# A change to a kernel

A Trainium2 kernel in Tile for eight cores. Each change is traced through the code before it is run; then its result is given, and at the end why.

## The inputs

From the reference program:

~~~python
D_MODEL = 1024
BATCH = 1
SEQ = 256
DEPTH = 2
HEAD_DIM = 64
D_MIX = D_MODEL
N_HEADS_TOTAL = D_MIX // HEAD_DIM
N_HEADS_DIL = N_HEADS_TOTAL // 2
N_LRU_BLOCKS = N_HEADS_TOTAL // 4
N_HEADS_SB = N_HEADS_TOTAL // 4
W_DIL = N_HEADS_DIL * HEAD_DIM
W_LRU = N_LRU_BLOCKS * HEAD_DIM
W_SB = N_HEADS_SB * HEAD_DIM
D_IN = 4 * W_DIL + 2 * W_LRU + 4 * W_SB
ROPE_DIM = HEAD_DIM // 4
ROPE_THETA = 500000.0
DILATED_PATTERNS = ((128, 1), (512, 4), (2048, 16))
CONV_WIDTH = 4
LRU_C = 8.0
Q_BLOCK = 128
EPS = 1e-6
kernel_name = 'hybrid_dilated_rglru_stickbreaking'
_drawn_inputs = setup_float32
def setup_float32(seed: int = 0) -> dict:
    key = jax.random.key(0)
    ks = jax.random.split(key, 13)
    f32 = jnp.float32
    x = jax.random.normal(ks[0], (BATCH, SEQ, D_MODEL), f32)
    norm_gain = 1.0 + 0.02 * jax.random.normal(ks[1], (DEPTH, D_MODEL), f32)
    w_in = jax.random.normal(ks[2], (DEPTH, D_MODEL, D_IN), f32) * D_MODEL ** -0.5
    conv_w = jax.random.normal(ks[3], (DEPTH, CONV_WIDTH, W_LRU), f32) * CONV_WIDTH ** -0.5
    conv_b = 0.01 * jax.random.normal(ks[4], (DEPTH, W_LRU), f32)
    gate_a_w = jax.random.normal(ks[5], (DEPTH, N_LRU_BLOCKS, HEAD_DIM, HEAD_DIM), f32) * HEAD_DIM ** -0.5
    gate_a_b = 0.01 * jax.random.normal(ks[6], (DEPTH, N_LRU_BLOCKS, HEAD_DIM), f32)
    gate_x_w = jax.random.normal(ks[7], (DEPTH, N_LRU_BLOCKS, HEAD_DIM, HEAD_DIM), f32) * HEAD_DIM ** -0.5
    gate_x_b = 0.01 * jax.random.normal(ks[8], (DEPTH, N_LRU_BLOCKS, HEAD_DIM), f32)
    u = jax.random.uniform(ks[9], (DEPTH, W_LRU), f32, minval=0.9, maxval=0.999)
    a0 = u ** (1.0 / LRU_C)
    lru_lambda = jnp.log(a0) - jnp.log1p(-a0)
    w_out = jax.random.normal(ks[10], (DEPTH, D_MIX, D_MODEL), f32) * D_MIX ** -0.5
    final_gain = 1.0 + 0.02 * jax.random.normal(ks[11], (D_MODEL,), f32)
    return {'x': x, 'norm_gain': norm_gain, 'w_in': w_in, 'conv_w': conv_w, 'conv_b': conv_b,
            'gate_a_w': gate_a_w, 'gate_a_b': gate_a_b, 'gate_x_w': gate_x_w, 'gate_x_b': gate_x_b,
            'lru_lambda': lru_lambda, 'w_out': w_out, 'final_gain': final_gain}
def setup_float32(seed=0):
    import zlib
    import numpy as np
    out = dict(_drawn_inputs(seed))
    spreads = {}
    factors = {'norm_gain': 4.688,
     'conv_b': 3.54,
     'gate_a_b': 29.979,
     'gate_x_b': 26.581,
     'final_gain': 8.008}
    for name, (base, spread) in spreads.items():
        noise = np.random.default_rng([zlib.crc32(name.encode()), seed]).standard_normal(out[name].shape)
        drawn = base * np.exp(spread * noise) if base else spread * noise
        out[name] = __import__('jax').numpy.asarray(drawn.astype(out[name].dtype))
    for name, factor in factors.items():
        out[name] = (out[name] * factor).astype(out[name].dtype)
    return out
def setup_inputs():
    return {k: jnp.asarray(v).astype(jnp.bfloat16) for k, v in setup_float32(0).items()}
~~~

## The kernel

This version passes the check below.

~~~python
import numpy as np
import ml_dtypes
from concourse import mybir
import concourse.bass as bass
BF = mybir.dt.bfloat16
F32 = mybir.dt.float32
HF = mybir.dt.float16
AF = mybir.ActivationFunctionType
ALU = mybir.AluOpType
AX = mybir.AxisListType
ET = mybir.EngineType
NEG = -30000.0
EPS = 1e-6
LOW = -43.0
A0, B0, L0, G0, V0, NC = 0, 128, 256, 384, 512, 608
CORES = ("core_a", "core_b", "hbm")
PAIR = ("core_a", "core_b")
GROUPS = [list(range(8))]
def input_shard_spec():
    return {
        "w_out": (None, None, CORES),
        "conv_w": (None, None, PAIR),
        "conv_b": (None, PAIR),
        "gate_a_w": (None, PAIR, None, "hbm"),
        "gate_a_b": (None, PAIR, "hbm"),
        "gate_x_w": (None, PAIR, None, "hbm"),
        "gate_x_b": (None, PAIR, "hbm"),
        "lru_lambda": (None, CORES),
        "final_gain": (CORES,),
    }
def _tables():
    bf = ml_dtypes.bfloat16
    q = np.arange(128)[:, None]
    k = np.arange(128)[None, :]
    def logc(delta):
        c = ((delta >= 0) & (delta <= 128)).astype(np.float64)
        c += (delta >= 0) & (delta % 4 == 0)
        c += (delta >= 0) & (delta % 16 == 0)
        v = np.where(c > 0, np.log(np.maximum(c, 1)), NEG)
        return v
    cb = np.stack([logc(q - k), logc(128 + q - k), logc(q - k)], axis=1).astype(np.float16)
    pos = np.arange(256, dtype=np.float64)
    inv = 500000.0 ** (-np.arange(0, 16, 2, dtype=np.float64) / 16)
    ang = inv[:, None] * pos[None, :]
    s = 8.0 ** -0.5
    c16 = np.concatenate([np.cos(ang), np.cos(ang)], 0) * s
    s16 = np.concatenate([-np.sin(ang), np.sin(ang)], 0) * s
    rope = np.concatenate([c16, s16], 0).astype(np.float32)
    sel = np.zeros((8, 64, 32))
    for r in range(8):
        for j in range(32):
            sel[r, (r % 2) * 32 + j, j] = 1.0
    return cb, rope, sel.astype(bf)
def flat(ap):
    return ap.rearrange("p a b -> p (a b)")
def kernel(tc, ins, outs):
    nc = tc.nc
    out = outs[0]
    x_d, w_d, wo_d = ins["x"], ins["w_in"], ins["w_out"]
    cb_np, rope_np, sel_np = _tables()
    cb_d = nc.inline_tensor(cb_np, name="cb")
    rope_d = nc.inline_tensor(rope_np, name="rope")
    sel_d = nc.inline_tensor(sel_np, name="sel")
    V, S, P, T = nc.vector, nc.scalar, nc.gpsimd, nc.tensor
    with tc.sbuf_pool(name="sb", bufs=1) as sb, tc.psum_pool(name="ps", bufs=1) as ps, \
            nc.allow_non_contiguous_dma(reason="small parameter loads"), \
            tc.manual_schedule(engines={ET.PE, ET.Activation, ET.DVE, ET.SP, ET.Pool}):
        def tl(shape, dt, name):
            return sb.tile(shape, dt, name=name)
        def pt(shape, tag, dt=F32):
            return ps.tile(shape, dt, tag=tag, name=tag)
        xn = tl([128, 2, 1024], BF, "xn")
        ng = tl([8, 128], BF, "ng")
        gw = tl([64, 2, 96], BF, "gw")
        gbr = tl([1, 2, 64], BF, "gbr")
        cw = tl([64, 2, 4], BF, "cw")
        cvb = tl([64, 2], BF, "cvb")
        lam = tl([32, 2], BF, "lam")
        nc.sync.dma_start(out=xn[:, 0, :], in_=x_d[0, 0:128, :])
        nc.scalar.dma_start(out=xn[:, 1, :], in_=x_d[0, 128:256, :])
        nc.scalar.dma_start(out=ng[:], in_=ins["norm_gain"][0, :].rearrange("(k p) -> k p", p=128))
        S.preload_act_table_set("natural_log_exp_and_others")
        pid = nc.sync.partition_id()
        pair = pid >> 1
        w = [tl([128, 8, NC], BF, f"w{l}") for l in range(2)]
        wo = [tl([128, 8, 128], BF, f"wo{l}") for l in range(2)]
        def wload(l, c0, n, src):
            nc.sync.dma_start(
                out=w[l][:, :, c0:c0 + n],
                in_=w_d[l].rearrange("(k p) e -> p k e", p=128)[:, :, bass.ds(src, n)])
        def wload_qk(l):
            wload(l, A0, 64, pid * 64)
            wload(l, B0, 64, pid * 64 + 512)
        def wload_gates(l):
            wload(l, G0, 64, pid * 64 + 1536)
            wload(l, G0 + 64, 32, pid * 32 + 2304)
            wload(l, G0 + 96, 32, pid * 32 + 3328)
        def wload_v(l):
            wload(l, V0 + 64, 32, pid * 32 + 3072)
            wload(l, V0, 64, pid * 64 + 1024)
        def wload_x(l):
            wload(l, L0, 64, pair * 64 + 2048)
        def wload_qs(l):
            wload(l, A0 + 64, 64, pair * 64 + 2560)
        def wload_ks(l):
            wload(l, B0 + 64, 64, pair * 64 + 2816)
        def woload(l):
            nc.sync.dma_start(out=wo[l][0:64, :, :], in_=wo_d[l, 0:512, :].rearrange("(r p) e -> p r e", p=64))
            nc.sync.dma_start(out=wo[l][64:96, :, :], in_=wo_d[l, 512:768, :].rearrange("(r p) e -> p r e", p=32))
            nc.sync.dma_start(out=wo[l][96:128, :, :], in_=wo_d[l, 768:1024, :].rearrange("(r p) e -> p r e", p=32))
        xs_nat = tl([128, 2, 128], BF, "xs_nat")
        hgb = tl([128, 1], BF, "hgb")
        wload_qk(0)
        nc.sync.dma_start(out=gw[:, 0, 64:96], in_=sel_d[bass.ds(pid, 1), :, :].rearrange("a i o -> i (a o)"))
        wload_x(0)
        wload_qs(0)
        wload_ks(0)
        wload_gates(0)
        wload_v(0)
        nc.sync.dma_start(out=xs_nat[:], in_=x_d[0].rearrange("(t p) d -> p t d", p=128)[:, :, bass.ds(pid * 128, 128)])
        nc.sync.dma_start(out=hgb[:], in_=ins["norm_gain"][1, bass.ds(pid * 128, 128)].rearrange("(p a) -> p a", a=1))
        woload(0)
        wload_x(1)
        wload_qk(1)
        wload_qs(1)
        wload_gates(1)
        def prep_rot(l, c):
            dst = L0 + (64 if c == A0 else 96)
            P.tensor_copy(w[l][:, :, dst:dst + 8], w[l][:, :, c + 8:c + 16])
            P.tensor_copy(w[l][:, :, dst + 8:dst + 16], w[l][:, :, c:c + 8])
        zer = tl([128, 256], HF, "zer")
        V.memset(zer[:], 0.0)
        for l in range(2):
            V.memset(w[l][:, :, L0 + 80:L0 + 96], 0.0)
            V.memset(w[l][:, :, L0 + 112:L0 + 128], 0.0)
        gen = tl([128, 8, 128], HF, "gen")
        V.memset(gen[:, 0, :], 0.0)
        P.affine_select(out=gen[:, 0, :], in_=gen[:, 0, :], pattern=[[-1, 128]], base=0, channel_multiplier=1, compare_op=ALU.not_equal, fill=1.0)
        rope = tl([128, 2, 256], F32, "rope")
        V.memset(rope[:, 0, :], 8.0 ** -0.5)
        V.memset(rope[:, 1, :], 0.0)
        P.dma_start(out=gw[:, :, 0:32], in_=ins["gate_a_w"][:, 0, :, :].rearrange("l i o -> i l o"))
        P.dma_start(out=gw[:, :, 32:64], in_=ins["gate_x_w"][:, 0, :, :].rearrange("l i o -> i l o"))
        P.dma_start(out=cw[:], in_=ins["conv_w"][:, :, :].rearrange("l w c -> c l w"))
        P.dma_start(out=rope[0:16, 0, :], in_=rope_d[0:16, :])
        P.dma_start(out=rope[64:80, 1, :], in_=rope_d[16:32, :])
        P.dma_start(out=lam[:], in_=ins["lru_lambda"][:, :].rearrange("l c -> c l"))
        P.dma_start(out=cvb[:], in_=ins["conv_b"][:, :].rearrange("l c -> c l"))
        prep_rot(0, A0)
        P.dma_start(out=gbr[:, :, 0:32], in_=ins["gate_a_b"][:, 0, :].unsqueeze(0))
        P.dma_start(out=gbr[:, :, 32:64], in_=ins["gate_x_b"][:, 0, :].unsqueeze(0))
        prep_rot(0, B0)
        cb = tl([128, 3, 128], HF, "cbt")
        P.dma_start(out=cb[:], in_=cb_d[:, :, :])
        V.memset(gen[:, 1:4, :], 0.0)
        for i in (1, 3):
            P.affine_select(out=gen[:, i, :], in_=gen[:, i, :], pattern=[[1, 128]], base=0, channel_multiplier=-1, compare_op=ALU.is_gt, fill=NEG)
        V.memset(gen[:, 4, :], -1.0)
        P.affine_select(out=gen[:, 4, :], in_=gen[:, 4, :], pattern=[[-1, 128]], base=0, channel_multiplier=1, compare_op=ALU.is_ge, fill=0.0)
        V.memset(gen[:, 5, :], -1.0)
        V.memset(gen[:, 6:8, :], 0.0)
        shc = flat(gen[:, 6:8, :])
        P.affine_select(out=shc, in_=shc, pattern=[[-1, 256]], base=1, channel_multiplier=1, compare_op=ALU.not_equal, fill=1.0)
        ident, zmask, tri, mones = gen[:, 0, :], gen[:, 1:4, :], gen[:, 4, :], gen[:, 5, :]
        fg = tl([128, 128], BF, "fg")
        P.dma_start(out=fg[:], in_=ins["final_gain"][:].partition_broadcast(128))
        onesr = tl([128, 128], HF, "onesr")
        V.memset(onesr[:], 1.0)
        onec = tl([128, 1], BF, "onec")
        V.memset(onec[:], 1.0 / 1024)
        epst = tl([128, 1], F32, "epst")
        V.memset(epst[:], EPS)
        xl = [tl([65, 259], HF, f"xl{l}") for l in range(2)]
        wc = [tl([65, 4, 96], BF, f"wc{l}") for l in range(2)]
        for l in range(2):
            V.memset(xl[l][0:64, 0:3], 0.0)
            V.memset(xl[l][64:65, :], 1.0)
            V.memset(wc[l][64:65, :, :], 0.0)
        dmy = pt([128, 256], "D")
        def dummy(n):
            for _ in range(n):
                T.matmul(dmy[:], zer[:, 0:128], zer[:], start=True, stop=True)
        def prep_conv(l, eng):
            if l == 1:
                eng.tensor_copy(gw[:, 1, 64:96], gw[:, 0, 64:96])
            for j in range(4):
                eng.tensor_scalar(wc[l][0:64, j, :], gw[:, l, :], cwf[:, l, j:j + 1], None, ALU.mult)
        dummy(18)
        cwf = tl([64, 2, 4], F32, "cwf")
        hgain = tl([128, 1], F32, "hgain")
        lamf = tl([32, 2], F32, "lamf")
        le = tl([32, 2], F32, "le")
        lsl = tl([32, 2], F32, "lsl")
        ss = tl([128, 3], F32, "ss")
        junk = tl([128, 1024], BF, "junk")
        junk2 = tl([128, 1024], BF, "junk2")
        S.activation(junk[:], xn[:, 0, :], AF.Square, accum_out=ss[:, 0:1])
        V.scalar_tensor_tensor(junk2[:, 0:512], xn[:, 1, 0:512], 1.0, xn[:, 1, 0:512], ALU.mult, ALU.mult, accum_out=ss[:, 1:2])
        S.activation(junk2[:, 512:1024], xn[:, 1, 512:1024], AF.Square, accum_out=ss[:, 2:3])
        V.tensor_tensor(ss[:, 1:2], ss[:, 1:2], ss[:, 2:3], ALU.add)
        rs = tl([128, 2], F32, "rs")
        dr = tl([128, 2, 128], HF, "dr")
        S.activation(rs[:], ss[:, 0:2], AF.Ln, scale=1.0 / 1024, bias=epst[:])
        S.activation(rs[:], rs[:], AF.Exp, scale=-0.5)
        ngp = pt([128, 8], "m")
        ngT = tl([128, 8], F32, "ngT")
        T.matmul(ngp[:], ng[:], gen[0:8, 0, 0:8], start=True, stop=True)
        V.tensor_copy(ngT[:], ngp[:])
        for t in range(2):
            V.tensor_scalar(dr[:, t, :], ident, rs[:, t:t + 1], None, ALU.mult)
        V.tensor_copy(cwf[:], cw[:])
        dummy(2)
        hT = tl([128, 8, 256], HF, "hT")
        def trans(k):
            tp = pt([128, 256], ("tp1", "Z", "B", "A", "m", "G")[k % 6])
            for t in range(2):
                T.matmul(tp[:, t * 128:(t + 1) * 128], xn[:, t, k * 128:(k + 1) * 128], dr[:, t, :], start=(t == 0), stop=(t == 1))
            if k % 2 == 0:
                V.tensor_scalar(hT[:, k, :], tp[:], ngT[:, k:k + 1], None, ALU.mult)
            else:
                S.mul(hT[:, k, :], tp[:], ngT[:, k:k + 1])
        def prep_bias(l):
            bp = pt([1, 96], "m")
            T.matmul(bp[:], cvb[:, l:l + 1], gw[:, l, :], start=True, stop=True)
            V.tensor_tensor(wc[l][64:65, 3, 0:64], bp[:, 0:64], gbr[:, l, :], ALU.add)
            V.tensor_copy(wc[l][64:65, 3, 64:96], bp[:, 64:96])
        prep_conv(1, P)
        prep_rot(1, A0)
        prep_rot(1, B0)
        yall = [tl([128, 8, 256], HF, f"yall{l}") for l in range(2)]
        hall = tl([128, 8, 256], BF, "hall")
        hg = tl([128, 256], BF, "hg")
        sqo = tl([128, 256], BF, "sqo")
        ssp = tl([128, 2], F32, "ssp")
        ssall = tl([128, 8, 2], F32, "ssall")
        hown = tl([128, 256], BF, "hown")
        for l in range(2):
            W = w[l]
            h = hT if l == 0 else hall
            def mm(p, c0, n, k):
                T.matmul(p, W[:, k, c0:c0 + n], h[:, k, :], start=(k == 0), stop=(k == 7))
            def projT(tag, c0, n):
                p = pt([128, 256], tag)
                for k in range(8):
                    mm(p[0:n, :], c0, n, k)
                return p
            gs = tl([128, 256], F32, f"gs{l}")
            eg = tl([128, 256], F32, f"eg{l}")
            sg = tl([128, 256], F32, f"sg{l}")
            eri = tl([64, 256], F32, f"eri{l}")
            Cr, Sr, rbc, rtok = rope[:, 0, :], rope[:, 1, :], None, None
            if l == 0:
                pL = pt([128, 256], "L")
                for k in range(8):
                    trans(k)
                    if k >= 6:
                        mm(pL[:], L0, 128, k - 6)
                for k in range(2, 8):
                    mm(pL[:], L0, 128, k)
                prep_conv(0, V)
                S.copy(xl[l][0:64, 3:259], pL[0:64, :])
                prep_bias(0)
                V.tensor_copy(rope[96:112, 1, :], rope[64:80, 1, :])
                V.tensor_copy(lamf[:], lam[:])
                S.activation(le[:], lamf[:], AF.Abs)
                S.activation(le[:], le[:], AF.Exp, scale=-1.0)
                S.activation(le[:], le[:], AF.Ln, bias=1.0)
                V.tensor_scalar(lamf[:], lamf[:], 0.0, 8.0, ALU.min, ALU.mult)
                V.scalar_tensor_tensor(lsl[:], le[:], -8.0, lamf[:], ALU.mult, ALU.add)
            else:
                ssr = tl([128, 2], F32, "ssr")
                V.tensor_reduce(ssr[:], ssall[:].rearrange("p r t -> p t r"), AX.X, ALU.add)
                rtok = tl([128, 2], F32, "rtok")
                S.activation(rtok[:], ssr[:], AF.Ln, bias=epst[:])
                S.activation(rtok[:], rtok[:], AF.Exp, scale=-0.5)
                dr2 = tl([128, 2, 128], HF, "dr2")
                rp = pt([128, 256], "Z")
                pL = pt([128, 256], "L")
                for k in range(3):
                    mm(pL[:], L0, 128, k)
                for t in range(2):
                    V.tensor_scalar(dr2[:, t, :], ident, rtok[:, t:t + 1], None, ALU.mult)
                    T.matmul(rp[:, t * 128:(t + 1) * 128], onesr[:], dr2[:, t, :], start=(t == 0), stop=(t == 1))
                for k in range(3, 8):
                    mm(pL[:], L0, 128, k)
                pG = pt([128, 256], "G")
                for k in range(4):
                    mm(pG[:], G0, 128, k)
                rbc = tl([128, 256], F32, "rbc")
                S.copy(rbc[:], rp[:])
                crt = tl([128, 2, 256], F32, "crt")
                V.tensor_tensor(xl[l][0:64, 3:259], pL[0:64, :], rbc[0:64, :], ALU.mult)
                P.tensor_tensor(crt[:, 1, :], rope[:, 1, :], rbc[:], ALU.mult)
                Cr, Sr = crt[:, 0, :], crt[:, 1, :]
            def gates_in():
                if l == 0:
                    S.copy(gs[:], pG[:])
                else:
                    V.tensor_tensor(gs[:], pG[:], rbc[:], ALU.mult)
                V.tensor_scalar(eg[:], gs[:], LOW, None, ALU.max)
                S.activation(eg[:], eg[:], AF.Exp, scale=-1.0)
            qT = tl([128, 256], HF, f"qT{l}")
            kT = tl([128, 256], HF, f"kT{l}")
            if l == 0:
                pA = projT("A", A0, 128)
            pg = pt([96, 256], "m")
            for j in range(4):
                T.matmul(pg[:], wc[l][:, j, :], xl[l][:, j:j + 256], start=(j == 0), stop=(j == 3))
            V.tensor_scalar(eri[:], pg[0:64, :], LOW, None, ALU.max)
            S.activation(eri[:], eri[:], AF.Exp, scale=-1.0)
            S.activation(eri[:], eri[:], AF.Ln, bias=1.0)
            S.activation(eri[:], eri[:], AF.Exp, scale=-1.0)
            if l == 1:
                for k in range(4, 8):
                    mm(pG[:], G0, 128, k)
                gates_in()
                V.tensor_tensor(crt[:, 0, :], rope[:, 0, :], rbc[:], ALU.mult)
                pA = projT("A", A0, 128)
            V.tensor_tensor(qT[:], pA[:], Cr, ALU.mult)
            pB = projT("B", B0, 128)
            if l == 0:
                pG = projT("G", G0, 128)
            pR = pL
            la = tl([128, 4, 256], F32, f"la{l}")
            a, ix, m, hl = (la[64:96, i, :] for i in range(4))
            S.activation(a, eri[0:32, :], AF.Exp, scale=lsl[:, l:l + 1])
            P.tensor_tensor(m, a, a, ALU.mult)
            if l == 1:
                S.activation(eg[:], eg[:], AF.Ln, bias=1.0)
                S.activation(eg[:], eg[:], AF.Exp, scale=-1.0)
                P.tensor_tensor(sg[:], gs[:], eg[:], ALU.mult)
            tqk = tl([32, 2, 256], HF, f"tqk{l}")
            V.tensor_tensor(tqk[:, 0, :], pR[64:96, :], Sr[64:96, :], ALU.mult)
            V.tensor_tensor(tqk[:, 1, :], pR[96:128, :], Sr[96:128, :], ALU.mult)
            V.tensor_tensor(qT[0:32, :], qT[0:32, :], tqk[:, 0, :], ALU.add)
            V.tensor_tensor(ix, pg[64:96, :], eri[32:64, :], ALU.mult)
            V.tensor_tensor(kT[:], pB[:], Cr, ALU.mult)
            V.tensor_tensor(kT[0:32, :], kT[0:32, :], tqk[:, 1, :], ALU.add)
            pZ = pt([128, 3, 128], "Z")
            T.matmul(flat(pZ[:]), ident, flat(zmask), start=True, stop=False)
            pS = pt([128, 3, 128], "A")
            T.matmul(flat(pS[:]), ident, flat(cb[:]), start=True, stop=False)
            pW = pt([128, 3, 128], "L")
            T.matmul(flat(pW[:]), ident, flat(zmask), start=True, stop=False)
            T.matmul(flat(pZ[:, 0:2, :]), kT[64:128, 0:128], qT[64:128, :], start=False, stop=False)
            T.matmul(pZ[:, 2, :], kT[64:128, 128:256], qT[64:128, 128:256], start=False, stop=True)
            T.matmul(pS[:, 0, :], qT[0:64, 0:128], kT[0:64, 0:128], start=False, stop=False)
            T.matmul(flat(pS[:, 1:3, :]), qT[0:64, 128:256], kT[0:64, :], start=False, stop=True)
            ez = tl([128, 3, 128], F32, f"ez{l}")
            V.tensor_scalar(ez[:], pZ[:], -LOW, None, ALU.min)
            S.activation(ez[:], ez[:], AF.Exp)
            S.activation(ez[:], ez[:], AF.Ln, bias=1.0)
            S.activation(m, m, AF.Ln, scale=-0.9999999, bias=1.0)
            nm = tl([128, 2], F32, f"nm{l}")
            V.tensor_reduce(nm[:, 0:1], pS[:, 0, :], AX.X, ALU.max, negate=True)
            V.tensor_reduce(nm[:, 1:2], flat(pS[:, 1:3, :]), AX.X, ALU.max, negate=True)
            pe = tl([128, 3, 128], HF, f"pe{l}")
            sm = tl([128, 2], F32, f"sm{l}")
            S.activation(pe[:, 0, :], pS[:, 0, :], AF.Exp, bias=nm[:, 0:1], accum_out=sm[:, 0:1])
            S.activation(flat(pe[:, 1:3, :]), flat(pS[:, 1:3, :]), AF.Exp, bias=nm[:, 1:2], accum_out=sm[:, 1:2])
            S.activation(m, m, AF.Exp, scale=0.5)
            P.tensor_tensor(ix, ix, m, ALU.mult)
            pv = pt([128, 2, 96], "tp1")
            for t in range(2):
                for k in range(8):
                    T.matmul(pv[:, t, :], h[:, k, t * 128:(t + 1) * 128], W[:, k, V0:V0 + 96], start=(k == 0), stop=(k == 7))
            dummy(4)
            sp = tl([128, 3, 128], HF, f"sp{l}")
            V.scalar_tensor_tensor(sp[:], pZ[:], 30000.0, ez[:], ALU.min, ALU.max)
            v = tl([128, 2, 96], HF, f"v{l}")
            if l == 0:
                V.tensor_copy(v[:], pv[:])
            else:
                for t in range(2):
                    V.tensor_scalar(v[:, t, :], pv[:, t, :], rtok[:, t:t + 1], None, ALU.mult)
            T.matmul(flat(pW[:]), tri, flat(sp[:]), start=False, stop=False)
            T.matmul(pW[:, 1, :], mones, sp[:, 2, :], start=False, stop=True)
            dummy(2)
            stick = tl([128, 3, 128], HF, f"stick{l}")
            S.activation(stick[:], pW[:], AF.Exp)
            if l == 0:
                gates_in()
                S.activation(eg[:], eg[:], AF.Ln, bias=1.0)
            rsm = tl([128, 2], F32, f"rsm{l}")
            dg = tl([128, 2, 128], HF, f"dg{l}")
            V.reciprocal(rsm[:], sm[:])
            for t in range(2):
                V.tensor_scalar(dg[:, t, :], ident, rsm[:, t:t + 1], None, ALU.mult)
            pPT = pt([128, 3, 128], "B")
            pT = tl([128, 3, 128], HF, f"pT{l}")
            for b in range(3):
                T.matmul(pPT[:, b, :], pe[:, b, :], dg[:, min(b, 1), :], start=True, stop=True)
            dummy(1)
            S.copy(pT[:], pPT[:])
            if l == 0:
                S.activation(eg[:], eg[:], AF.Exp, scale=-1.0)
                P.tensor_tensor(sg[:], gs[:], eg[:], ALU.mult)
            pd = pt([128, 2, 32], "tp1")
            T.matmul(pd[:, 0, :], shc[:, 0:128], v[:, 0, 64:96], start=True, stop=False)
            T.matmul(pd[:, 1, :], shc[:, 128:256], v[:, 0, 64:96], start=False, stop=False)
            T.matmul(pd[:, 1, :], shc[:, 0:128], v[:, 1, 64:96], start=False, stop=True)
            dv = tl([128, 2, 32], HF, f"dv{l}")
            V.tensor_tensor(dv[:], pd[:], v[:, :, 64:96], ALU.subtract)
            y = tl([128, 256], HF, f"y{l}")
            V.tensor_tensor_scan(hl, a, ix, 0.0, ALU.mult, ALU.add)
            P.tensor_tensor(y[64:96, :], hl, sg[64:96, :], ALU.mult)
            dummy(2)
            py = pt([64, 256], "B")
            T.matmul(py[:], v[:, 0, 0:64], flat(pT[:, 0:2, :]), start=True, stop=False)
            T.matmul(py[:, 128:256], v[:, 1, 0:64], pT[:, 2, :], start=False, stop=True)
            pys = pt([32, 256], "Z")
            T.matmul(pys[:], v[:, 0, 64:96], shc, start=True, stop=False)
            T.matmul(pys[:, 128:256], v[:, 1, 64:96], shc[:, 0:128], start=False, stop=False)
            T.matmul(pys[:], dv[:, 0, :], flat(stick[:, 0:2, :]), start=False, stop=False)
            T.matmul(pys[:, 128:256], dv[:, 1, :], stick[:, 2, :], start=False, stop=True)
            V.tensor_tensor(y[0:64, :], py[:], sg[0:64, :], ALU.mult)
            V.tensor_tensor(y[96:128, :], pys[:], sg[96:128, :], ALU.mult)
            Y = yall[l]
            pieces, groups = ((64, 96), (0, 64), (96, 128)), ((0, 96), (96, 128))
            with tc.collective(replica_groups=GROUPS, shared_outs=[Y[:]], sems=3) as cc:
                incs = [cc.remote_dma_broadcast_einops(Y[p0:p1], y[p0:p1, :], remote_sem=cc.sems[i], repeat="R p f -> S p R f")
                        for i, (p0, p1) in enumerate(pieces)]
                for i, (p0, p1) in enumerate(pieces):
                    cc.wait_inc(cc.sems[i], incs[i], acquire=[Y[p0:p1]])
            if l == 0:
                V.memset(w[1][:, 0, B0 + 64:B0 + 65], 0.0)
                V.memset(w[1][:, 0, V0:V0 + 1], 0.0)
                V.memset(w[1][:, 0, V0 + 64:V0 + 65], 0.0)
                wload_ks(1)
                wload_v(1)
                prep_bias(1)
                V.tensor_copy(hgain[:], hgb[:])
                po = pt([128, 256], "A")
                for t in range(2):
                    T.matmul(po[:, t * 128:(t + 1) * 128], xs_nat[:, t, :], ident, start=(t == 0), stop=False)
                dummy(12)
                for i, (p0, p1) in enumerate(groups):
                    for r in range(8):
                        T.matmul(po[:], wo[0][p0:p1, r, :], Y[p0:p1, r, :], start=False, stop=(r == 7 and i == 1))
                S.mul(hg[:, 0:128], po[:, 0:128], hgain[:])
                S.activation(sqo[:], po[:], AF.Square)
                S.mul(hg[:, 128:256], po[:, 128:256], hgain[:])
                pss = pt([128, 2], "B")
                for t in range(2):
                    T.matmul(pss[:, t:t + 1], sqo[:, t * 128:(t + 1) * 128], onec[:], start=(t == 0), stop=(t == 1))
                V.tensor_copy(ssp[:], pss[:])
                V.tensor_copy(hown[:], po[:])
                dummy(12)
                with tc.collective(replica_groups=GROUPS, shared_outs=[hall[:], ssall[:]], sems=2) as cc:
                    inc = cc.remote_dma_broadcast_einops(hall[:, :, 0:128], hg[:, 0:128], remote_sem=cc.sems[0], repeat="R p f -> S p R f")
                    inc2 = cc.remote_dma_broadcast_einops(ssall[:], ssp[:], remote_sem=cc.sems[1], repeat="R p f -> S p R f")
                    inc += cc.remote_dma_broadcast_einops(hall[:, :, 128:256], hg[:, 128:256], remote_sem=cc.sems[0], repeat="R p f -> S p R f")
                    cc.wait_inc(cc.sems[1], inc2, acquire=[ssall[:]])
                    cc.wait_inc(cc.sems[0], inc, acquire=[hall[:]])
                V.memset(wo[1][:, 0, 0:1], 0.0)
                woload(1)
            else:
                fin = tl([128, 130], F32, "fin")
                finb = fin[:, 0:128].bitcast(BF)
                finall = tl([128, 8, 130], F32, "finall")
                fss = fin[:, 128:130]
                po = [pt([128, 128], "AG"[t]) for t in range(2)]
                for t in range(2):
                    T.matmul(po[t][:], hown[:, t * 128:(t + 1) * 128], ident, start=True, stop=False)
                dummy(12)
                for i, (p0, p1) in enumerate(groups):
                    for t in range(2):
                        for r in range(8):
                            T.matmul(po[t][:], Y[p0:p1, r, t * 128:(t + 1) * 128], wo[1][p0:p1, r, :], start=False, stop=(r == 7 and i == 1))
                for t in range(2):
                    S.activation(junk[:, 0:128], po[t][:], AF.Square, accum_out=fss[:, t:t + 1])
                    V.tensor_tensor(finb[:, t * 128:(t + 1) * 128], po[t][:], fg[:], ALU.mult)
                with tc.collective(replica_groups=GROUPS, shared_outs=[finall[:]], sems=1) as cc:
                    inc = cc.remote_dma_broadcast_einops(finall[:], fin[:], remote_sem=cc.sems[0], repeat="R p f -> S p R f")
                    cc.wait_inc(cc.sems[0], inc, acquire=[finall[:]])
                fr = tl([128, 2], F32, "fr")
                V.tensor_reduce(fr[:], finall[:, :, 128:130].rearrange("p r t -> p t r"), AX.X, ALU.add)
                S.activation(fr[:], fr[:], AF.Ln, scale=1.0 / 1024, bias=epst[:])
                S.activation(fr[:], fr[:], AF.Exp, scale=-0.5)
                ot = tl([128, 2, 1024], BF, "ot")
                for t in range(2):
                    V.tensor_scalar(ot[:, t, :].rearrange("p (r c) -> p r c", r=8), finall[:, :, t * 64:(t + 1) * 64].bitcast(BF), fr[:, t:t + 1], None, ALU.mult)
                    eng = nc.sync if t == 0 else nc.scalar
                    eng.dma_start(out=out[0, t * 128:(t + 1) * 128, :], in_=ot[:, t, :])
~~~

## The check

Each version is built for the chip and then run in the instruction-level simulator with its race detector on. The run must end, and the outputs must be finite and agree with the reference within bounds. A version can fail by a data race, a semaphore race, a deadlock, NaN or inf, wrong values, a read of memory that it has not written, or a refusal by the build. The simulator fills memory that was never written with NaN and refuses most reads of bytes that still belong to an earlier tile. Tile gives a tile its slot at its first write; tiles of one tag take their slots in the order in which the code first writes them, while other ready work may be reordered; a deadlock over slots is found when the kernel is built. The race detector takes semaphore waits and drains, with what follows from them, as order. Queue order serves between TensorE's matmuls and transposes, except in the row-tile case below; on another engine it does not order a compute instruction's write after an earlier compute instruction's read, whatever the distance. It also counts as data races, when nothing orders them, two engines on one PSUM bank and 32-partition quadrant, reads included; two matmuls from different row tiles of one tiling mode into one bank and quadrant; and two Pool instructions in which different Q7 cores both read or both write the same 16 partitions, the cores being counted from each operand's start partition. A wait on an engine's compute instruction covers its earlier compute instructions. Most reads of SBUF or PSUM bytes last written under another tensor's name are refused, padding included.

## Change 1, to the kernel above

~~~diff
--- before.py
+++ after.py
@@ -72,7 +72,8 @@
         xn = tl([128, 2, 1024], BF, "xn")
         ng = tl([8, 128], BF, "ng")
         gw = tl([64, 2, 96], BF, "gw")
-        gbr = tl([1, 2, 64], BF, "gbr")
+        gbt = tl([96, 2], BF, "gbt")
+        bcol = tl([96, 2], F32, "bcol")
         cw = tl([64, 2, 4], BF, "cw")
         cvb = tl([64, 2], BF, "cvb")
         lam = tl([32, 2], BF, "lam")
@@ -147,8 +148,8 @@
         P.dma_start(out=lam[:], in_=ins["lru_lambda"][:, :].rearrange("l c -> c l"))
         P.dma_start(out=cvb[:], in_=ins["conv_b"][:, :].rearrange("l c -> c l"))
         prep_rot(0, A0)
-        P.dma_start(out=gbr[:, :, 0:32], in_=ins["gate_a_b"][:, 0, :].unsqueeze(0))
-        P.dma_start(out=gbr[:, :, 32:64], in_=ins["gate_x_b"][:, 0, :].unsqueeze(0))
+        P.dma_start(out=gbt[0:32, :], in_=ins["gate_a_b"][:, 0, :].rearrange("l c -> c l"))
+        P.dma_start(out=gbt[32:64, :], in_=ins["gate_x_b"][:, 0, :].rearrange("l c -> c l"))
         prep_rot(0, B0)
         cb = tl([128, 3, 128], HF, "cbt")
         P.dma_start(out=cb[:], in_=cb_d[:, :, :])
@@ -170,12 +171,11 @@
         V.memset(onec[:], 1.0 / 1024)
         epst = tl([128, 1], F32, "epst")
         V.memset(epst[:], EPS)
-        xl = [tl([65, 259], HF, f"xl{l}") for l in range(2)]
-        wc = [tl([65, 4, 96], BF, f"wc{l}") for l in range(2)]
+        xl = [tl([64, 259], HF, f"xl{l}") for l in range(2)]
+        wc = [tl([64, 4, 96], BF, f"wc{l}") for l in range(2)]
         for l in range(2):
-            V.memset(xl[l][0:64, 0:3], 0.0)
-            V.memset(xl[l][64:65, :], 1.0)
-            V.memset(wc[l][64:65, :, :], 0.0)
+            V.memset(xl[l][:, 0:3], 0.0)
+        V.memset(gbt[64:96, :], 0.0)
         dmy = pt([128, 256], "D")
         def dummy(n):
             for _ in range(n):
@@ -184,7 +184,7 @@
             if l == 1:
                 eng.tensor_copy(gw[:, 1, 64:96], gw[:, 0, 64:96])
             for j in range(4):
-                eng.tensor_scalar(wc[l][0:64, j, :], gw[:, l, :], cwf[:, l, j:j + 1], None, ALU.mult)
+                eng.tensor_scalar(wc[l][:, j, :], gw[:, l, :], cwf[:, l, j:j + 1], None, ALU.mult)
         dummy(18)
         cwf = tl([64, 2, 4], F32, "cwf")
         hgain = tl([128, 1], F32, "hgain")
@@ -220,15 +220,12 @@
             else:
                 S.mul(hT[:, k, :], tp[:], ngT[:, k:k + 1])
         def prep_bias(l):
-            bp = pt([1, 96], "m")
-            T.matmul(bp[:], cvb[:, l:l + 1], gw[:, l, :], start=True, stop=True)
-            V.tensor_tensor(wc[l][64:65, 3, 0:64], bp[:, 0:64], gbr[:, l, :], ALU.add)
-            V.tensor_copy(wc[l][64:65, 3, 64:96], bp[:, 64:96])
+            bp = pt([96, 1], "D")
+            T.matmul(bp[:], gw[:, l, :], cvb[:, l:l + 1], start=True, stop=True)
+            V.tensor_tensor(bcol[:, l:l + 1], bp[:], gbt[:, l:l + 1], ALU.add)
         prep_conv(1, P)
-        prep_rot(1, A0)
-        prep_rot(1, B0)
         yall = [tl([128, 8, 256], HF, f"yall{l}") for l in range(2)]
-        hall = tl([128, 8, 256], BF, "hall")
+        hall = tl([128, 2, 8, 128], BF, "hall")
         hg = tl([128, 256], BF, "hg")
         sqo = tl([128, 256], BF, "sqo")
         ssp = tl([128, 2], F32, "ssp")
@@ -236,30 +233,75 @@
         hown = tl([128, 256], BF, "hown")
         for l in range(2):
             W = w[l]
-            h = hT if l == 0 else hall
-            def mm(p, c0, n, k):
-                T.matmul(p, W[:, k, c0:c0 + n], h[:, k, :], start=(k == 0), stop=(k == 7))
-            def projT(tag, c0, n):
+            Y = yall[l]
+            sends = tc.collective(replica_groups=GROUPS, shared_outs=[Y[:]], sems=3)
+            ycc = sends.__enter__()
+            def hk(k, t=None):
+                if l == 0:
+                    return hT[:, k, :] if t is None else hT[:, k, t * 128:(t + 1) * 128]
+                return hall[:, :, k, :] if t is None else hall[:, t, k, :]
+            def projT(tag, c0):
                 p = pt([128, 256], tag)
                 for k in range(8):
-                    mm(p[0:n, :], c0, n, k)
+                    T.matmul(p[:], W[:, k, c0:c0 + 128], hk(k), start=(k == 0), stop=(k == 7))
                 return p
+            def half(p, c0, t):
+                for k in range(8):
+                    T.matmul(p[:, t * 128:(t + 1) * 128], W[:, k, c0:c0 + 128], hk(k, t), start=(k == 0 and t == 0), stop=(k == 7 and t == 1))
             gs = tl([128, 256], F32, f"gs{l}")
             eg = tl([128, 256], F32, f"eg{l}")
             sg = tl([128, 256], F32, f"sg{l}")
             eri = tl([64, 256], F32, f"eri{l}")
+            qT = tl([128, 256], HF, f"qT{l}")
+            kT = tl([128, 256], HF, f"kT{l}")
             Cr, Sr, rbc, rtok = rope[:, 0, :], rope[:, 1, :], None, None
             if l == 0:
                 pL = pt([128, 256], "L")
+                def mmL(k):
+                    T.matmul(pL[:], W[:, k, L0:L0 + 128], hk(k), start=(k == 0), stop=(k == 7))
                 for k in range(8):
                     trans(k)
                     if k >= 6:
-                        mm(pL[:], L0, 128, k - 6)
+                        mmL(k - 6)
                 for k in range(2, 8):
-                    mm(pL[:], L0, 128, k)
+                    mmL(k)
                 prep_conv(0, V)
-                S.copy(xl[l][0:64, 3:259], pL[0:64, :])
+                S.copy(xl[l][:, 3:259], pL[0:64, :])
+                pA = projT("A", A0)
                 prep_bias(0)
+            else:
+                pL = pt([128, 256], "L")
+                pA = pt([128, 256], "A")
+                half(pL, L0, 0)
+                half(pA, A0, 0)
+                ssr = tl([128, 2], F32, "ssr")
+                V.tensor_reduce(ssr[:], ssall[:].rearrange("p r t -> p t r"), AX.X, ALU.add)
+                rtok = tl([128, 2], F32, "rtok")
+                S.activation(rtok[:], ssr[:], AF.Ln, bias=epst[:])
+                S.activation(rtok[:], rtok[:], AF.Exp, scale=-0.5)
+                dr2 = tl([128, 2, 128], HF, "dr2")
+                rp = pt([128, 256], "Z")
+                for t in range(2):
+                    V.tensor_scalar(dr2[:, t, :], ident, rtok[:, t:t + 1], None, ALU.mult)
+                    T.matmul(rp[:, t * 128:(t + 1) * 128], onesr[:], dr2[:, t, :], start=(t == 0), stop=(t == 1))
+                rbc = tl([128, 256], F32, "rbc")
+                S.copy(rbc[:], rp[:])
+                crt = tl([128, 2, 256], F32, "crt")
+                half(pL, L0, 1)
+                half(pA, A0, 1)
+                V.tensor_tensor(xl[l][:, 3:259], pL[0:64, :], rbc[0:64, :], ALU.mult)
+                P.tensor_tensor(crt[:, 1, :], rope[:, 1, :], rbc[:], ALU.mult)
+                V.tensor_tensor(crt[:, 0, :], rope[:, 0, :], rbc[:], ALU.mult)
+                Cr, Sr = crt[:, 0, :], crt[:, 1, :]
+            pg = pt([96, 256], "m")
+            for j in range(4):
+                T.matmul(pg[:], wc[l][:, j, :], xl[l][:, j:j + 256], start=(j == 0), stop=(j == 3))
+            V.tensor_tensor(qT[:], pA[:], Cr, ALU.mult)
+            V.tensor_scalar(eri[:], pg[0:64, :], bcol[0:64, l:l + 1], LOW, ALU.add, ALU.max)
+            S.activation(eri[:], eri[:], AF.Exp, scale=-1.0)
+            S.activation(eri[:], eri[:], AF.Ln, bias=1.0)
+            S.activation(eri[:], eri[:], AF.Exp, scale=-1.0)
+            if l == 0:
                 V.tensor_copy(rope[96:112, 1, :], rope[64:80, 1, :])
                 V.tensor_copy(lamf[:], lam[:])
                 S.activation(le[:], lamf[:], AF.Abs)
@@ -267,75 +309,20 @@
                 S.activation(le[:], le[:], AF.Ln, bias=1.0)
                 V.tensor_scalar(lamf[:], lamf[:], 0.0, 8.0, ALU.min, ALU.mult)
                 V.scalar_tensor_tensor(lsl[:], le[:], -8.0, lamf[:], ALU.mult, ALU.add)
-            else:
-                ssr = tl([128, 2], F32, "ssr")
-                V.tensor_reduce(ssr[:], ssall[:].rearrange("p r t -> p t r"), AX.X, ALU.add)
-                rtok = tl([128, 2], F32, "rtok")
-                S.activation(rtok[:], ssr[:], AF.Ln, bias=epst[:])
-                S.activation(rtok[:], rtok[:], AF.Exp, scale=-0.5)
-                dr2 = tl([128, 2, 128], HF, "dr2")
-                rp = pt([128, 256], "Z")
-                pL = pt([128, 256], "L")
-                for k in range(3):
-                    mm(pL[:], L0, 128, k)
-                for t in range(2):
-                    V.tensor_scalar(dr2[:, t, :], ident, rtok[:, t:t + 1], None, ALU.mult)
-                    T.matmul(rp[:, t * 128:(t + 1) * 128], onesr[:], dr2[:, t, :], start=(t == 0), stop=(t == 1))
-                for k in range(3, 8):
-                    mm(pL[:], L0, 128, k)
-                pG = pt([128, 256], "G")
-                for k in range(4):
-                    mm(pG[:], G0, 128, k)
-                rbc = tl([128, 256], F32, "rbc")
-                S.copy(rbc[:], rp[:])
-                crt = tl([128, 2, 256], F32, "crt")
-                V.tensor_tensor(xl[l][0:64, 3:259], pL[0:64, :], rbc[0:64, :], ALU.mult)
-                P.tensor_tensor(crt[:, 1, :], rope[:, 1, :], rbc[:], ALU.mult)
-                Cr, Sr = crt[:, 0, :], crt[:, 1, :]
-            def gates_in():
-                if l == 0:
-                    S.copy(gs[:], pG[:])
-                else:
-                    V.tensor_tensor(gs[:], pG[:], rbc[:], ALU.mult)
-                V.tensor_scalar(eg[:], gs[:], LOW, None, ALU.max)
-                S.activation(eg[:], eg[:], AF.Exp, scale=-1.0)
-            qT = tl([128, 256], HF, f"qT{l}")
-            kT = tl([128, 256], HF, f"kT{l}")
-            if l == 0:
-                pA = projT("A", A0, 128)
-            pg = pt([96, 256], "m")
-            for j in range(4):
-                T.matmul(pg[:], wc[l][:, j, :], xl[l][:, j:j + 256], start=(j == 0), stop=(j == 3))
-            V.tensor_scalar(eri[:], pg[0:64, :], LOW, None, ALU.max)
-            S.activation(eri[:], eri[:], AF.Exp, scale=-1.0)
-            S.activation(eri[:], eri[:], AF.Ln, bias=1.0)
-            S.activation(eri[:], eri[:], AF.Exp, scale=-1.0)
-            if l == 1:
-                for k in range(4, 8):
-                    mm(pG[:], G0, 128, k)
-                gates_in()
-                V.tensor_tensor(crt[:, 0, :], rope[:, 0, :], rbc[:], ALU.mult)
-                pA = projT("A", A0, 128)
-            V.tensor_tensor(qT[:], pA[:], Cr, ALU.mult)
-            pB = projT("B", B0, 128)
-            if l == 0:
-                pG = projT("G", G0, 128)
-            pR = pL
+            pB = projT("B", B0)
+            pG = projT("G", G0)
             la = tl([128, 4, 256], F32, f"la{l}")
             a, ix, m, hl = (la[64:96, i, :] for i in range(4))
             S.activation(a, eri[0:32, :], AF.Exp, scale=lsl[:, l:l + 1])
             P.tensor_tensor(m, a, a, ALU.mult)
-            if l == 1:
-                S.activation(eg[:], eg[:], AF.Ln, bias=1.0)
-                S.activation(eg[:], eg[:], AF.Exp, scale=-1.0)
-                P.tensor_tensor(sg[:], gs[:], eg[:], ALU.mult)
+            if l == 0:
+                S.copy(gs[:], pG[:])
             tqk = tl([32, 2, 256], HF, f"tqk{l}")
-            V.tensor_tensor(tqk[:, 0, :], pR[64:96, :], Sr[64:96, :], ALU.mult)
-            V.tensor_tensor(tqk[:, 1, :], pR[96:128, :], Sr[96:128, :], ALU.mult)
-            V.tensor_tensor(qT[0:32, :], qT[0:32, :], tqk[:, 0, :], ALU.add)
-            V.tensor_tensor(ix, pg[64:96, :], eri[32:64, :], ALU.mult)
+            V.tensor_tensor(tqk[:, 0, :], pL[64:96, :], Sr[64:96, :], ALU.mult)
+            V.tensor_tensor(tqk[:, 1, :], pL[96:128, :], Sr[96:128, :], ALU.mult)
             V.tensor_tensor(kT[:], pB[:], Cr, ALU.mult)
             V.tensor_tensor(kT[0:32, :], kT[0:32, :], tqk[:, 1, :], ALU.add)
+            V.tensor_tensor(qT[0:32, :], qT[0:32, :], tqk[:, 0, :], ALU.add)
             pZ = pt([128, 3, 128], "Z")
             T.matmul(flat(pZ[:]), ident, flat(zmask), start=True, stop=False)
             pS = pt([128, 3, 128], "A")
@@ -350,23 +337,29 @@
             V.tensor_scalar(ez[:], pZ[:], -LOW, None, ALU.min)
             S.activation(ez[:], ez[:], AF.Exp)
             S.activation(ez[:], ez[:], AF.Ln, bias=1.0)
-            S.activation(m, m, AF.Ln, scale=-0.9999999, bias=1.0)
             nm = tl([128, 2], F32, f"nm{l}")
             V.tensor_reduce(nm[:, 0:1], pS[:, 0, :], AX.X, ALU.max, negate=True)
             V.tensor_reduce(nm[:, 1:2], flat(pS[:, 1:3, :]), AX.X, ALU.max, negate=True)
+            V.scalar_tensor_tensor(ix, pg[64:96, :], bcol[64:96, l:l + 1], eri[32:64, :], ALU.add, ALU.mult)
+            if l == 1:
+                V.tensor_tensor(gs[:], pG[:], rbc[:], ALU.mult)
+            S.activation(m, m, AF.Ln, scale=-0.9999999, bias=1.0)
+            S.activation(m, m, AF.Exp, scale=0.5)
+            P.tensor_tensor(ix, ix, m, ALU.mult)
             pe = tl([128, 3, 128], HF, f"pe{l}")
             sm = tl([128, 2], F32, f"sm{l}")
             S.activation(pe[:, 0, :], pS[:, 0, :], AF.Exp, bias=nm[:, 0:1], accum_out=sm[:, 0:1])
             S.activation(flat(pe[:, 1:3, :]), flat(pS[:, 1:3, :]), AF.Exp, bias=nm[:, 1:2], accum_out=sm[:, 1:2])
-            S.activation(m, m, AF.Exp, scale=0.5)
-            P.tensor_tensor(ix, ix, m, ALU.mult)
             pv = pt([128, 2, 96], "tp1")
             for t in range(2):
                 for k in range(8):
-                    T.matmul(pv[:, t, :], h[:, k, t * 128:(t + 1) * 128], W[:, k, V0:V0 + 96], start=(k == 0), stop=(k == 7))
+                    T.matmul(pv[:, t, :], hk(k, t), W[:, k, V0:V0 + 96], start=(k == 0), stop=(k == 7))
             dummy(4)
             sp = tl([128, 3, 128], HF, f"sp{l}")
             V.scalar_tensor_tensor(sp[:], pZ[:], 30000.0, ez[:], ALU.min, ALU.max)
+            V.tensor_scalar(eg[:], gs[:], LOW, None, ALU.max)
+            S.activation(eg[:], eg[:], AF.Exp, scale=-1.0)
+            S.activation(eg[:], eg[:], AF.Ln, bias=1.0)
             v = tl([128, 2, 96], HF, f"v{l}")
             if l == 0:
                 V.tensor_copy(v[:], pv[:])
@@ -378,9 +371,8 @@
             dummy(2)
             stick = tl([128, 3, 128], HF, f"stick{l}")
             S.activation(stick[:], pW[:], AF.Exp)
-            if l == 0:
-                gates_in()
-                S.activation(eg[:], eg[:], AF.Ln, bias=1.0)
+            S.activation(eg[:], eg[:], AF.Exp, scale=-1.0)
+            P.tensor_tensor(sg[:], gs[:], eg[:], ALU.mult)
             rsm = tl([128, 2], F32, f"rsm{l}")
             dg = tl([128, 2, 128], HF, f"dg{l}")
             V.reciprocal(rsm[:], sm[:])
@@ -392,9 +384,6 @@
                 T.matmul(pPT[:, b, :], pe[:, b, :], dg[:, min(b, 1), :], start=True, stop=True)
             dummy(1)
             S.copy(pT[:], pPT[:])
-            if l == 0:
-                S.activation(eg[:], eg[:], AF.Exp, scale=-1.0)
-                P.tensor_tensor(sg[:], gs[:], eg[:], ALU.mult)
             pd = pt([128, 2, 32], "tp1")
             T.matmul(pd[:, 0, :], shc[:, 0:128], v[:, 0, 64:96], start=True, stop=False)
             T.matmul(pd[:, 1, :], shc[:, 128:256], v[:, 0, 64:96], start=False, stop=False)
@@ -403,7 +392,6 @@
             V.tensor_tensor(dv[:], pd[:], v[:, :, 64:96], ALU.subtract)
             y = tl([128, 256], HF, f"y{l}")
             V.tensor_tensor_scan(hl, a, ix, 0.0, ALU.mult, ALU.add)
-            P.tensor_tensor(y[64:96, :], hl, sg[64:96, :], ALU.mult)
             dummy(2)
             py = pt([64, 256], "B")
             T.matmul(py[:], v[:, 0, 0:64], flat(pT[:, 0:2, :]), start=True, stop=False)
@@ -413,15 +401,18 @@
             T.matmul(pys[:, 128:256], v[:, 1, 64:96], shc[:, 0:128], start=False, stop=False)
             T.matmul(pys[:], dv[:, 0, :], flat(stick[:, 0:2, :]), start=False, stop=False)
             T.matmul(pys[:, 128:256], dv[:, 1, :], stick[:, 2, :], start=False, stop=True)
+            V.tensor_tensor(y[64:96, :], hl, sg[64:96, :], ALU.mult)
             V.tensor_tensor(y[0:64, :], py[:], sg[0:64, :], ALU.mult)
             V.tensor_tensor(y[96:128, :], pys[:], sg[96:128, :], ALU.mult)
-            Y = yall[l]
+            if l == 0:
+                prep_rot(1, A0)
+                prep_rot(1, B0)
             pieces, groups = ((64, 96), (0, 64), (96, 128)), ((0, 96), (96, 128))
-            with tc.collective(replica_groups=GROUPS, shared_outs=[Y[:]], sems=3) as cc:
-                incs = [cc.remote_dma_broadcast_einops(Y[p0:p1], y[p0:p1, :], remote_sem=cc.sems[i], repeat="R p f -> S p R f")
-                        for i, (p0, p1) in enumerate(pieces)]
-                for i, (p0, p1) in enumerate(pieces):
-                    cc.wait_inc(cc.sems[i], incs[i], acquire=[Y[p0:p1]])
+            incs = [ycc.remote_dma_broadcast_einops(Y[p0:p1], y[p0:p1, :], remote_sem=ycc.sems[i], repeat="R p f -> S p R f")
+                    for i, (p0, p1) in enumerate(pieces)]
+            for i, (p0, p1) in enumerate(pieces):
+                ycc.wait_inc(ycc.sems[i], incs[i], acquire=[Y[p0:p1]])
+            sends.__exit__(None, None, None)
             if l == 0:
                 V.memset(w[1][:, 0, B0 + 64:B0 + 65], 0.0)
                 V.memset(w[1][:, 0, V0:V0 + 1], 0.0)
@@ -430,6 +421,8 @@
                 wload_v(1)
                 prep_bias(1)
                 V.tensor_copy(hgain[:], hgb[:])
+                sends = tc.collective(replica_groups=GROUPS, shared_outs=[hall[:], ssall[:]], sems=3)
+                hcc = sends.__enter__()
                 po = pt([128, 256], "A")
                 for t in range(2):
                     T.matmul(po[:, t * 128:(t + 1) * 128], xs_nat[:, t, :], ident, start=(t == 0), stop=False)
@@ -446,19 +439,20 @@
                 V.tensor_copy(ssp[:], pss[:])
                 V.tensor_copy(hown[:], po[:])
                 dummy(12)
-                with tc.collective(replica_groups=GROUPS, shared_outs=[hall[:], ssall[:]], sems=2) as cc:
-                    inc = cc.remote_dma_broadcast_einops(hall[:, :, 0:128], hg[:, 0:128], remote_sem=cc.sems[0], repeat="R p f -> S p R f")
-                    inc2 = cc.remote_dma_broadcast_einops(ssall[:], ssp[:], remote_sem=cc.sems[1], repeat="R p f -> S p R f")
-                    inc += cc.remote_dma_broadcast_einops(hall[:, :, 128:256], hg[:, 128:256], remote_sem=cc.sems[0], repeat="R p f -> S p R f")
-                    cc.wait_inc(cc.sems[1], inc2, acquire=[ssall[:]])
-                    cc.wait_inc(cc.sems[0], inc, acquire=[hall[:]])
+                inc0 = hcc.remote_dma_broadcast_einops(hall[:, 0], hg[:, 0:128], remote_sem=hcc.sems[0], repeat="R p f -> S p R f")
+                inc1 = hcc.remote_dma_broadcast_einops(ssall[:], ssp[:], remote_sem=hcc.sems[1], repeat="R p f -> S p R f")
+                inc2 = hcc.remote_dma_broadcast_einops(hall[:, 1], hg[:, 128:256], remote_sem=hcc.sems[2], repeat="R p f -> S p R f")
+                hcc.wait_inc(hcc.sems[0], inc0, acquire=[hall[:, 0]])
+                hcc.wait_inc(hcc.sems[1], inc1, acquire=[ssall[:]])
+                hcc.wait_inc(hcc.sems[2], inc2, acquire=[hall[:, 1]])
+                sends.__exit__(None, None, None)
                 V.memset(wo[1][:, 0, 0:1], 0.0)
                 woload(1)
             else:
-                fin = tl([128, 130], F32, "fin")
-                finb = fin[:, 0:128].bitcast(BF)
-                finall = tl([128, 8, 130], F32, "finall")
-                fss = fin[:, 128:130]
+                fin = [tl([128, 65], F32, f"fin{t}") for t in range(2)]
+                finall = [tl([128, 8, 65], F32, f"finall{t}") for t in range(2)]
+                sends = tc.collective(replica_groups=GROUPS, shared_outs=[finall[0][:], finall[1][:]], sems=2)
+                fcc = sends.__enter__()
                 po = [pt([128, 128], "AG"[t]) for t in range(2)]
                 for t in range(2):
                     T.matmul(po[t][:], hown[:, t * 128:(t + 1) * 128], ident, start=True, stop=False)
@@ -468,17 +462,19 @@
                         for r in range(8):
                             T.matmul(po[t][:], Y[p0:p1, r, t * 128:(t + 1) * 128], wo[1][p0:p1, r, :], start=False, stop=(r == 7 and i == 1))
                 for t in range(2):
-                    S.activation(junk[:, 0:128], po[t][:], AF.Square, accum_out=fss[:, t:t + 1])
-                    V.tensor_tensor(finb[:, t * 128:(t + 1) * 128], po[t][:], fg[:], ALU.mult)
-                with tc.collective(replica_groups=GROUPS, shared_outs=[finall[:]], sems=1) as cc:
-                    inc = cc.remote_dma_broadcast_einops(finall[:], fin[:], remote_sem=cc.sems[0], repeat="R p f -> S p R f")
-                    cc.wait_inc(cc.sems[0], inc, acquire=[finall[:]])
+                    S.activation(junk[:, 0:128], po[t][:], AF.Square, accum_out=fin[t][:, 64:65])
+                    V.tensor_tensor(fin[t][:, 0:64].bitcast(BF), po[t][:], fg[:], ALU.mult)
+                incs = [fcc.remote_dma_broadcast_einops(finall[t][:], fin[t][:], remote_sem=fcc.sems[t], repeat="R p f -> S p R f")
+                        for t in range(2)]
+                for t in range(2):
+                    fcc.wait_inc(fcc.sems[t], incs[t], acquire=[finall[t][:]])
+                sends.__exit__(None, None, None)
                 fr = tl([128, 2], F32, "fr")
-                V.tensor_reduce(fr[:], finall[:, :, 128:130].rearrange("p r t -> p t r"), AX.X, ALU.add)
-                S.activation(fr[:], fr[:], AF.Ln, scale=1.0 / 1024, bias=epst[:])
-                S.activation(fr[:], fr[:], AF.Exp, scale=-0.5)
                 ot = tl([128, 2, 1024], BF, "ot")
                 for t in range(2):
-                    V.tensor_scalar(ot[:, t, :].rearrange("p (r c) -> p r c", r=8), finall[:, :, t * 64:(t + 1) * 64].bitcast(BF), fr[:, t:t + 1], None, ALU.mult)
+                    V.tensor_reduce(fr[:, t:t + 1], finall[t][:, :, 64], AX.X, ALU.add)
+                    S.activation(fr[:, t:t + 1], fr[:, t:t + 1], AF.Ln, scale=1.0 / 1024, bias=epst[:])
+                    S.activation(fr[:, t:t + 1], fr[:, t:t + 1], AF.Exp, scale=-0.5)
+                    V.tensor_scalar(ot[:, t, :].rearrange("p (r c) -> p r c", r=8), finall[t][:, :, 0:64].bitcast(BF), fr[:, t:t + 1], None, ALU.mult)
                     eng = nc.sync if t == 0 else nc.scalar
                     eng.dma_start(out=out[0, t * 128:(t + 1) * 128, :], in_=ot[:, t, :])
~~~

### Trace

1. The hunks, in order.
 - `gbr` becomes `gbt` [96,2] and `bcol` [96,2]; two transposing bias loads on the Pool queue.
 - `xl`, `wc` lose row 64; `gbt[64:96]` gets a memset; `prep_conv` writes all 64 rows.
 - `prep_bias`: `bp` is [96,1], tag "m" becomes tag "D"; it writes `bcol`.
 - `prep_rot(1, ...)` moves to the end of layer 0; `hall` becomes [128,2,8,128].
 - Collective contexts are opened early by `__enter__`; `hk`, `projT` and `half` replace `mm`.
 - Layer 1 computes L and A by token halves; `pg` bias moves into vector operations through `bcol`.
 - `ix`, `gs`, `eg`, `sg` and `y[64:96]` change place or form.
 - The hall sends use three semaphores; `fin` and `finall` split into two tiles, each with its semaphore.

2. Bias data. `gbt[0:32]` and `gbt[32:64]` are loaded by DMA, and `V.memset(gbt[64:96, :], 0.0)` fills the rest, so all 96 rows exist before `bcol[:, l:l+1] = bp + gbt`. The matmul contracts 64 rows: `gw[:, l, :]` is 64x96, `cvb[:, l:l+1]` is 64x1, result 96x1. For l=0, `gw[:,0,64:96]` comes from `sel_d`; for l=1 `prep_conv(1, P)` copies it. Rows 64:96 get the selected conv bias. The values are complete.

3. Row 64 removed. `wc[l][:, j, :]` and `xl[l][:, j:j+256]` now both have 64 rows; `xl[:, 0:3]` is memset and 3:259 is written from `pL`. j=0 reads 0:256, j=3 reads 3:259, all written. The former bias row is replaced by `bcol[0:64]` on `eri` and `bcol[64:96]` on `ix`. No unwritten read here.

4. Tag "D". Which tile holds this bank? The kernel runs `dmy = pt([128, 256], "D")` once, and the pool has `bufs=1`. `dummy(18)` writes `dmy` first, so `dmy` takes the only D slot. The new `bp = pt([96, 1], "D")` needs the same slot at its first write, the bias matmul in `prep_bias(0)`.
 When does `dmy` give the slot up? A tile's release depends on all its accessors. After `prep_bias(0)` the accessors include `dummy(4)` behind `pv`, `dummy(2)` behind `pW`, `dummy(1)` behind `pPT`, `dummy(12)` before the layer-0 output product, and, last, `dummy(12)` in the layer-1 tail. All write `dmy[:]`, the same tile object; `dummy` never allocates another.

5. Can the later dummies run ahead of `bp`? Both are TensorE instructions, and `manual_schedule` lists `ET.PE`, so TensorE keeps written order. The bias matmul for l=0 stands after `pA = projT("A", A0)` and before the `pg` matmuls; the dummies follow it. The bias matmul therefore waits for the release of `dmy`; that release waits for `dummy(4)` and later; those stand behind the bias matmul. This is a closed cycle. Even if the order were free, `dummy(4)` and the rest would all have to go before `bp`, and `prep_bias(1)` would need its slot likewise.
 In the earlier kernel `bp` had tag "m", whose neighbours `ngp`, the `trans(4)` tile and `pg` each finish their accesses before the next begins, so no such cycle existed. A wait for a slot that never comes is found at build.

6. PSUM elsewhere. Tags in use are D, tp1, Z, B, A, m, G, L: eight banks of eight, so D has no spare. In layer 1 `half(pL, L0, 0)` starts only at k=0, t=0, clearing the bank's bits; columns 128:256 at t=1 find their bits clear and overwrite at k=0, then add through k=7. The Trainium skill's PSUM page states that rule. `half(pA, A0, 0)` between them is in another bank and leaves L's bits alone.

7. Operand starts. `V.scalar_tensor_tensor(ix, pg[64:96, :], bcol[64:96, l:l+1], eri[32:64, :], ...)`: `pg` is in PSUM, `bcol` starts at SBUF partition 64, `eri` at 32. Is this legal? The Trainium skill's VectorE page says the back end compares start partitions of the SBUF inputs, pointer scalar included, of `scalar_tensor_tensor`, and refuses the instruction with NCC_IBIR297 when they differ. 64 and 32 differ, so this is a second fault, of the refusal kind, if the back end makes that comparison here. That check belongs to the compiler back end, which works on instructions that Tile has already scheduled; whether the builder checks sooner is not printed. The other new vector form, `eri` from `pg[0:64]` with `bcol[0:64]`, has one SBUF input and closes.

8. Moved copies. `prep_rot(1, A0)` and `prep_rot(1, B0)` read columns 0:16 of `w[1]` at A0 and B0, filled by `wload_qk(1)`, and write L0+64:L0+80 and L0+96:L0+112, read first in layer 1. Written before use; Tile tracks the dependence.

9. Hall. `hall[:, 0]` is [128,8,128], filled on `sems[0]`; `ssall` on `sems[1]`; `hall[:, 1]` on `sems[2]`. Each wait covers its own increment, so no mixing. `hk(k)` gives [128,2,128], tokens 0:128 then 128:256, matching columns 0:256.

10. Tail. `fin[t][:, 0:64].bitcast(BF)` holds 128 bf16, column 64 the sum of squares; `finall[t][:, :, 64]` reduces over 8 ranks. Each of the two sends has its own semaphore. Sizes agree.

11. Weighing. The slot cycle on D holds on every schedule and is met when Tile schedules TensorE, at the first bias matmul. The mismatched operand starts would be met after scheduling, unless the builder tests operands as they are issued. The forecast is a deadlock over PSUM slot D, found at build, with an operand refusal as the alternative.

Verdict before the run: it deadlocks (chance of passing: 3 in 100).

### Result

The version deadlocked.

~~~text
concourse.bass_interp.DeadlockException: Deadlock detected!
Tile D_325 (needed by I-326, InstMatmult from kernel.py::224) is waiting for a slot of tag 'D' (without tag= or offset=, a tile's tag is its name) of pool 'ps' (bufs=1); all of that tag's slots are held by D_203.
If the tiles on a line above must be live at the same time, raise bufs= for their tag or give some of them another tag.
Core 0, ins I-327, InstTensorTensor from kernel.py::225 deadlocked waiting for instruction I-326, InstMatmult from kernel.py::224 to complete in instruction I-327
Core 0, ins I-329, InstMatmult from kernel.py::298 deadlocked waiting for instruction I-326, InstMatmult from kernel.py::224 to start in instruction I-329
Core 0, ins I-330, InstMatmult from kernel.py::298 deadlocked waiting for instruction I-329, InstMatmult from kernel.py::298 to start in instruction I-330
Core 0, ins I-331, InstMatmult from kernel.py::298 deadlocked waiting for instruction I-330, InstMatmult from kernel.py::298 to start in instruction I-331
Core 0, ins I-333, InstTensorTensor from kernel.py::299 deadlocked waiting for instruction I-327, InstTensorTensor from kernel.py::225 to start in instruction I-333
Core 0, ins I-334, InstTensorScalarPtr from kernel.py::300 deadlocked waiting for instruction I-332, InstMatmult from kernel.py::298 to complete in instruction I-334
Core 0, ins I-334, InstTensorScalarPtr from kernel.py::300 deadlocked waiting for instruction I-327, InstTensorTensor from kernel.py::225 to complete in instruction I-334
Core 0, ins I-334, InstTensorScalarPtr from kernel.py::300 deadlocked waiting for instruction I-333, InstTensorTensor from kernel.py::299 to start in instruction I-334
Core 0, ins I-335, InstActivation from kernel.py::301 deadlocked waiting for instruction I-334, I
~~~

## Trying a fix

Steps 4 and 5 found it: D_325, the `bp` written by I-326, waits for the one 'D' slot, held by D_203, the `dmy` of later dummies. The repair returns `bp` to "m". Step 7's unequal starts, 64 and 32, are mended too, by a copy of the bias at 32.

~~~diff
--- before.py
+++ after.py
@@ -74,5 +74,5 @@
         gw = tl([64, 2, 96], BF, "gw")
         gbt = tl([96, 2], BF, "gbt")
-        bcol = tl([96, 2], F32, "bcol")
+        bcol = tl([96, 4], F32, "bcol")
         cw = tl([64, 2, 4], BF, "cw")
         cvb = tl([64, 2], BF, "cvb")
@@ -221,7 +221,8 @@
                 S.mul(hT[:, k, :], tp[:], ngT[:, k:k + 1])
         def prep_bias(l):
-            bp = pt([96, 1], "D")
+            bp = pt([96, 1], "m")
             T.matmul(bp[:], gw[:, l, :], cvb[:, l:l + 1], start=True, stop=True)
             V.tensor_tensor(bcol[:, l:l + 1], bp[:], gbt[:, l:l + 1], ALU.add)
+            V.tensor_copy(bcol[32:64, l + 2:l + 3], bp[64:96, :])
         prep_conv(1, P)
         yall = [tl([128, 8, 256], HF, f"yall{l}") for l in range(2)]
@@ -341,5 +342,5 @@
             V.tensor_reduce(nm[:, 0:1], pS[:, 0, :], AX.X, ALU.max, negate=True)
             V.tensor_reduce(nm[:, 1:2], flat(pS[:, 1:3, :]), AX.X, ALU.max, negate=True)
-            V.scalar_tensor_tensor(ix, pg[64:96, :], bcol[64:96, l:l + 1], eri[32:64, :], ALU.add, ALU.mult)
+            V.scalar_tensor_tensor(ix, pg[64:96, :], bcol[32:64, l + 2:l + 3], eri[32:64, :], ALU.add, ALU.mult)
             if l == 1:
                 V.tensor_tensor(gs[:], pG[:], rbc[:], ALU.mult)
~~~

Tag "m" is held in turn by `ngp`, the `trans(4)` tile, `bp`, `pg`, `bp` and `pg`, and the last use of each stands before the next first write, so no slot cycle remains. `bcol` grows by 8 bytes a partition, and both SBUF inputs of the `ix` operation start at 32. The remaining risk lies in the collectives opened early and the split `hall` and `fin`, which the deadlock kept from running. A pass is likely. Chance of passing: 77 in 100.

The patched version passed the check.

The pass confirms that the slot cycle on D is gone; the patched version was not run on a chip. The patch cures the fault for the check and keeps the change. The price is a wait: in each layer the `pg` matmuls now wait until both vector reads of `bp` are done. Tag "G" would also have served, since `trans(5)` and `pG` finish in time. The added copy and operand start were not tested alone.

## Why change 1 failed

The deciding rule is the slot rule: the check's text gives a tile its slot at its first write, and the message shows that a new tile waits while all slots of its tag are held, until an earlier tile gives one up.

Before the change, `bp` took tag "m", whose tiles are each used up before the next is first written, and `dmy` was the only tile of its own tag, so its late uses held up nobody.

On a chip. The build stops while the instructions are being ordered, so no program exists and nothing reaches a chip.

The trace in hindsight. The forecast of a deadlock was right, and steps 4 and 5 decided it: one D slot, later dummies on the same tile, TensorE in written order. 

Step 7's "so this is a second fault" is not shown by any run. The Trainium skill's VectorE page does give the refusal for starts 64 and 32, but the failing build stopped at the slot, and the patched version starts both operands at 32.

To carry over. When a tile is moved to another PSUM tag, find every tile object of that tag and its last use: with `bufs=1` and TensorE in written order, a tile that TensorE uses again later in the code never frees its slot for one that TensorE must write before that use.
